# A change to a kernel

A Trainium2 kernel in Tile. Each change is traced through the code before it is run; then its result is given, and at the end why.

## The inputs

From the reference program:

~~~python
D_MODEL = 1024
BATCH = 1
SEQ = 256
DEPTH = 1
N_BRANCH = 4
BRANCH_W = D_MODEL // 2
DN_HEADS = 4
DN_DK = BRANCH_W // DN_HEADS
DN_DV = BRANCH_W // DN_HEADS
DN_CHUNK = 64
CONV_W = 4
GM_GROUPS = 4
GM_CH = BRANCH_W // GM_GROUPS
GM_CHUNK = 128
SW_HEADS = 8
SW_KV_HEADS = 2
SW_HD = BRANCH_W // SW_HEADS
SW_WINDOW = 128
SW_BLOCK = 128
MEM_LEN = 256
XM_HEADS = 4
XM_HD = BRANCH_W // XM_HEADS
EPS = 1e-6
NEG_INF = -1e30
IN_SPLITS = [
    3 * BRANCH_W,
    BRANCH_W,
    DN_HEADS,
    DN_HEADS,
    2 * BRANCH_W,
    BRANCH_W,
    SW_HEADS * SW_HD,
    SW_KV_HEADS * SW_HD,
    SW_KV_HEADS * SW_HD,
    BRANCH_W,
    XM_HEADS * XM_HD,
    BRANCH_W,
    N_BRANCH * D_MODEL,
]
D_IN = sum(IN_SPLITS)
DEPTH_2 = 2
N_MIXERS = 2
RMS_EPS = 1e-6
FFN_HIDDEN = 2816
Q_BLOCK = 128
NEG = -1e30
MLA_HEADS = 16
MLA_Q_LORA = 384
MLA_KV_LORA = 256
MLA_NOPE = 64
MLA_ROPE = 32
MLA_V = 64
ROPE_THETA = 10000.0
NSA_HEADS = 16
NSA_GROUPS = 4
NSA_QK = 64
NSA_V = 64
def setup_inputs(seed=0):
    out = dict(first_inputs(seed))
    for name, value in second_inputs(seed + 1).items():
        if name != "x":
            out[name + "_2"] = value
    return out
def setup_inputs(seed=0):
    import zlib
    import numpy as np
    out = dict(_drawn_inputs(seed))
    spreads = {}
    factors = {'norm_mem': 5.956,
     'sinks': 6.086,
     'ffn_norm_a_2': 8.0,
     'mix_norm_2': 8.0,
     'ffn_norm_b_2': 8.0,
     'final_norm_2': 32.648,
     'mla_q_norm_2': 8.0,
     'mla_kv_norm_2': 8.0,
     'nsa_cmp_pos_k_2': 22.44,
     'nsa_cmp_pos_v_2': 30.912,
     'rel_bias_2': 4.884}
    for name, (base, spread) in spreads.items():
        noise = np.random.default_rng([zlib.crc32(name.encode()), seed]).standard_normal(out[name].shape)
        drawn = base * np.exp(spread * noise) if base else spread * noise
        out[name] = __import__('jax').numpy.asarray(drawn.astype(out[name].dtype))
    for name, factor in factors.items():
        out[name] = (out[name] * factor).astype(out[name].dtype)
    return out
~~~

## The kernel

This version passes the check below. Parts that the changes do not touch are left out, as marked.

~~~python
import math
from contextlib import ExitStack
import numpy as np
import concourse.bass as bass
import concourse.tile as tile
from concourse import mybir
from concourse._compat import with_exitstack
F32 = mybir.dt.float32
F32R = mybir.dt.float32r
BF = mybir.dt.bfloat16
AF = mybir.ActivationFunctionType
OP = mybir.AluOpType
AX = mybir.AxisListType
P = 128
# ... lines 15 to 24 left out
def _const_table(names):
    at, cols = {}, []
    def put(name, a):
# ... lines 28 to 34 left out
        cols.append(a)
    i = np.arange(P)
    put("ident", np.eye(P))
    put("triu", i[:, None] <= i[None, :])
# ... lines 39 to 46 left out
    while b < P:
        same = (i[:, None] // (2 * b)) == (i[None, :] // (2 * b))
        lv.append(same & (i[:, None] % (2 * b) < b) & (i[None, :] % (2 * b) >= b))
# ... lines 50 to 66 left out
_TABLE, _AT = _const_table(("ident", "triu", "ones", "cos", "sin"))
_TABLE2, _AT2 = _const_table(("decay_mask", "zero", "causal", "slide_prev", "slide_own", "levels", "bucket"))
def bcast_rows(ap1d, n):
    return bass.AP(tensor=ap1d.tensor, offset=ap1d.offset, ap=[[0, P], [1, n]])
# ... lines 71 to 73 left out
def two_blocks_kernel(ctx: ExitStack, tc: tile.TileContext, a, cst_dram, cst2_dram, out):
    nc = tc.nc
    ve, sc, pe, gp = nc.vector, nc.scalar, nc.tensor, nc.gpsimd
    con = ctx.enter_context(tc.tile_pool(name="con", bufs=1))
# ... lines 78 to 81 left out
    dram = ctx.enter_context(tc.tile_pool(name="dram", bufs=1, space=bass.MemoryType.DRAM))
    def dbg(name, ap):
        if DEBUG is not None:
            d = nc.dram_tensor("dbg_" + name, [int(s) for s in ap.shape], F32, kind="ExternalOutput").ap()
            nc.sync.dma_start(d, ap)
            DEBUG.append("dbg_" + name)
    def acc():
        return psum.tile([P, 512], F32, name="acc", bufs=2)
    def tr():
        return psum.tile([P, 512], F32, name="tr", bufs=2)
# ... lines 92 to 106 left out
    pending, beside = [], []
    pace = [1]
    def drip():
        for _ in range(pace[0]):
            step()
    def step():
        f = pending.pop(0) if pending else None
        if f:
            f()
        elif beside:
            g = beside.pop(0)
            try:
                next(g)
                beside.append(g)
            except StopIteration:
                pass
    def idle(n):
        for _ in range(n):
            yield
    def flush():
        while pending:
            step()
    def launch(g):
        beside.append(g)
        return g
    def finish(g):
        while g in beside:
            step()
        flush()
    def until(cond):
        while not cond():
            assert pending or beside
# ... lines 139 to 147 left out
    def C(name, lo=0, hi=None):
        c0, c1 = _AT[name]
        return cst[:, c0 + lo:(c1 if hi is None else c0 + hi)]
    ident = C("ident")
# ... lines 152 to 173 left out
    def units(W, r0, nk, c0, n, far=False):
        per_unit = min(nk, 2048 // n)
        out_ = []
        for k0 in range(0, nk, per_unit):
            m = min(per_unit, nk - k0)
            h, l = unit(W, r0 + k0 * P, m, c0, n, far=far)
            out_.append([(h[:, k, :], l[:, k, :]) for k in range(m)])
        return out_
    def mm3(ps, ah, al, bh, bl, start, stop):
        pe.matmul(ps, ah, bh, start=start, stop=False)
        drip()
        pe.matmul(ps, ah, bl, start=False, stop=False)
        drip()
        pe.matmul(ps, al, bh, start=False, stop=stop)
# ... lines 188 to 202 left out
    class Product:
# ... lines 204 to 208 left out
        def run(self, t, u):
            k0 = sum(len(v) for v in self.us[:u])
            if t not in self.banks:
                self.banks[t] = [self.ps_of() for _ in self.segs]
# ... lines 213 to 236 left out
    def ts(x, nk, W, r0, c0, n, evac, ps_of=acc):
        pr = Product(x, nk, W, r0, c0, n, lambda t, g, p: evac(t, p), ps_of=ps_of)
        for t in range(2):
            for u in range(len(pr.us)):
                pr.run(t, u)
    def ws(x, nk, W, r0, c0, n, evac):
        w = 512 if nk <= 4 else 256
        for j0 in range(0, n, w):
            h, l = unit(W, r0, nk, c0 + j0, w)
            for j1 in range(0, w, 256):
                pv = acc().rearrange("p (j t) -> p j t", j=2)
                for j in range(2):
                    js = slice(j1 + j * P, j1 + (j + 1) * P)
                    for k in range(nk):
                        xh, xl = (v[:, k % v.shape[1], :] for v in x[k // x[0][0].shape[1]])
                        mm3(pv[:, j, :], h[:, k, js], l[:, k, js], xh, xl, k == 0, k == nk - 1)
                evac((j0 + j1) // P, 2, pv)
    def ws2(x, nk, W, r0, c0, n, into, evac=None, scale=None):
        w = 512 if nk <= 4 else 256
        for j0 in range(0, n, w):
            h, l = unit(W, r0, nk, c0 + j0, w)
            for j1 in range(0, w, 256):
                b = (j0 + j1) // P
                dst = into(b)
                for j in range(2):
                    js = slice(j1 + j * P, j1 + (j + 1) * P)
                    ps = acc()
                    for k in range(nk):
                        pair = x[k // x[0][0].shape[1]]
                        kk = k % pair[0].shape[1]
                        for part in ("hl" if k == 0 else "lh"):
                            if part == "h":
                                pe.matmul(ps, h[:, k, js], pair.both(kk), start=k == 0, stop=k == nk - 1)
                                drip()
                            else:
                                pe.matmul(ps[:, :T], l[:, k, js], pair[0][:, kk, :], start=False, stop=False)
                            drip()
                    d = dst[:, j, :]
                    if scale is None:
                        sc.copy(d, ps[:, T:])
                        ve.tensor_add(d, d, ps[:, :T])
                    else:
                        sc.activation(d, ps[:, T:], AF.Copy, scale=scale)
                        ve.scalar_tensor_tensor(d, ps[:, :T], scale, d, op0=OP.mult, op1=OP.add)
                if evac:
                    evac(b, 2, dst)
    def rstd(ss, eps, n=1):
        r = small.tile([P, n], F32, name=f"rstd{n}")
        gp.tensor_scalar(r, ss, eps, None, op0=OP.add)
        gp.tensor_tensor(r, r, nhalf[:, :n], op=OP.pow)
        return r
    def sumsq(src, dst, scale):
        n = src.shape[-1]
        junk = per.tile([P, 512], BF, name="junk", bufs=1)
        sc.activation(junk[:, :n], src, AF.Square, scale=scale, accum_out=dst)
    def rstd2(ss, eps):
        r = small.tile([P, 1], F32, name="rstd1")
        gp.tensor_scalar(r, ss[:, 0:1], ss[:, 1:2], eps, op0=OP.add, op1=OP.add)
        gp.tensor_tensor(r, r, nhalf[:, :1], op=OP.pow)
        return r
    def rstd_of(src, eps):
        ss = small.tile([P, 2], F32, name="ss2")
        for m in range(2):
# ... lines 300 to 313 stand in the diff
        per_pair = dst[0][0].shape[1]
        for b0 in range(0, nb, 4):
            w = min(4, nb - b0)
            def after(ps, b0=b0, w=w):
                pv = ps[:, :w * P].rearrange("p (b n) -> p b n", b=w)
                k = col0 + b0
                pair, k = dst[k // per_pair], k % per_pair
                h = pair[0][:, k:k + w, t * P:(t + 1) * P]
                l = pair[1][:, k:k + w, t * P:(t + 1) * P]
                sc.copy(h, pv)
                ve.tensor_sub(l, pv, f32(h))
            pending.extend(transposes(lambda b, b0=b0: src[:, (b0 + b) * P:(b0 + b + 1) * P], w, after))
        if wait is None:
            flush()
    def xpair():
        return [Pair(per.tile([P, 8, 2, T], F32R, name="xT", bufs=1))]
    def ypair():
        h = per.tile([P, 4, T], F32R, name="yTh", bufs=2)
        l = per.tile([P, 4, T], F32R, name="yTl", bufs=2)
        return (h, l)
    def gain(ap1d, n=D):
        g = per.tile([P, D], F32, name="gain", bufs=1)
        nc.sync.dma_start(g[:, :n], bcast_rows(ap1d, n))
        return g[:, :n]
    halves = [slice(0, 512), slice(512, 1024)]
    def norm_T(src, g, dst, t, wait=None):
        r = rstd_of([src[:, m] for m in halves], EPS)
        for i, m in enumerate(halves):
            xn = per.tile([P, 512], F32, name="xn", bufs=2)
            last = ve.scalar_tensor_tensor(xn, src[:, m], r, g[:, m], op0=OP.mult, op1=OP.mult)
            split_T(xn, 4, dst, t, 4 * i, wait if i == 0 or wait is None else 0)
        return last.ins
    class Normed:
        def __init__(self, ap1d):
            self.ap, self.x = ap1d, None
        def load(self):
            self.g = gain(self.ap)
        def __call__(self, t, lag=LAG_NORM):
            if self.x is None:
                self.x = xpair()
            flush()
            with tc.high_priority(offset=100):
                norm_T(res[:, t, :], self.g, self.x, t, lag)
    def silu2(dst, ps, ph):
        th = ph.tile([P, 512], F32, name="th", bufs=2)
        n = 1
        for s in ps.shape[1:]:
            n *= s
        thv = th[:, :n]
        if len(ps.shape) == 3:
            thv = thv.rearrange("p (a b) -> p a b", a=ps.shape[1])
        sc.activation(thv, ps, AF.Tanh, scale=0.5)
        ve.scalar_tensor_tensor(dst, thv, 1.0, ps, op0=OP.add, op1=OP.mult)
    def gelu2(dst, src, ph, w=512):
        n = src.shape[-1]
        q = ph.tile([P, w], F32, name="th", bufs=2)
        sc.activation(q[:, :n], src, AF.Square)
        ve.tensor_scalar(q[:, :n], q[:, :n], 0.044715, 1.0, op0=OP.mult, op1=OP.add)
        ve.tensor_mul(q[:, :n], q[:, :n], src)
        sc.activation(q[:, :n], q[:, :n], AF.Tanh, scale=math.sqrt(2.0 / math.pi))
        ve.scalar_tensor_tensor(dst, q[:, :n], 1.0, src, op0=OP.add, op1=OP.mult)
    identb = con.tile([P, P], BF)
    DECAY, CAUSAL, CAUSAL2, SLIDE = maskb[:, 0, :], maskb[:, 2, :], maskb[:, 1:3, :], maskb[:, 3:5, :]
    def attention(quads, mm, pool, evac, bufs=3, couples=(), twins=None):
        n = len(quads)
        pr, pT = {}, {}
        for i in range(n + 2):
# ... lines 381 to 387 stand in the diff
                def after(pt, i=i, nb=nb):
                    pT[i - 1] = pool.tile([P, 512], F32, name="pT", bufs=bufs)
                    evac(pT[i - 1][:, :nb * P], pt[:, :nb * P])
                pending.extend(transposes(lambda b: p[:, b * P:(b + 1) * P], nb, after))
                yield
            if i < n:
                while len(quads[i]) > 3 and not quads[i][3]():
                    yield
                if i not in pr:
# ... lines 397 to 408 stand in the diff
    def first(nxt):
        w_in = a["w_in"][0]
        px = ExitStack()
        ph = px.enter_context(tc.tile_pool(name="b1", bufs=1))
        mm, po = mixer_banks(px, ("mm", 2), ("po", 2))
        xT = xpair()
        def za_unit(k0, nk):
            h, l = unit(w_in, k0 * P, nk, 1536, 520, [slice(k, k + 1) for k in range(nk)])
            return [(h[:, k, :], l[:, k, :]) for k in range(nk)]
        psx = ExitStack()
        pst = psx.enter_context(tc.tile_pool(name="start", bufs=1))
        gain_pre = gain(a["norm_pre"][0])
        with tc.high_priority(offset=100):
            normed = norm_T(res[:, 0, :], gain_pre, xT, 0)
        with tc.issue_after(normed):
            us = [za_unit(0, 3)]
        nc.sync.dma_start(res[:, 1, :], a["x"][0, P:T, :])
        us += [za_unit(3, 3), za_unit(6, 2)]
        norm_T(res[:, 1, :], gain_pre, xT, 1, 16)
        nc.sync.dma_start(cst[:, P:], cst_dram[:, P:])
        ve.tensor_copy(identb, ident)
        mk = pst.tile([P, 5, P], F32)
        c0 = _AT2["decay_mask"][0]
        nc.sync.dma_start(mk, cst2_dram[:, c0:c0 + 5 * P].rearrange("p (m n) -> p m n", m=5))
        ve.tensor_copy(maskb, mk)
        psx.close()
        def hb(col):
            return col[:, :, None].to_broadcast([P, 4, P])
        def heads4(ap):
            return ap.rearrange("p (h n) -> p h n", h=4)
        y = {}
        def z_ws(name, c0):
            z = ph.tile([P, 4, T], F32, name="y_" + name)
            y[name] = z
            ws(xT, 8, w_in, 0, c0, 512, lambda j0, w, pv: silu2(z[:, j0:j0 + w, :], pv, ph))
        bl = ph.tile([P, 2, 8], F32)
        y["a"] = ph.tile([P, 2, 512], F32, name="y_a")
        def ev_za(t, g, p):
            if g == 0:
                silu2(y["a"][:, t, 0:256], p, ph)
            else:
                silu2(y["a"][:, t, 256:512], p[:, 0:256], ph)
                ve.tensor_copy(bl[:, t, :], p[:, 256:264])
        bk = iter((acc, acc, mm, mm))
        pr = Product(xT, 8, w_in, 0, 1536, 520, ev_za, segs=[(0, 256), (256, 520)], ps_of=lambda: next(bk)(), us=us)
        in_turns([(pr, u) for u in range(len(pr.us))])
        few = ph.tile([P, 104], F32)
        alog, dtb = few[:, 96:100], few[:, 100:104]
        nc.sync.dma_start(alog, bcast_rows(a["a_log"][0], 4))
        nc.sync.dma_start(dtb, bcast_rows(a["dt_bias"][0], 4))
        snk = ph.tile([P, 8], F32)
        nc.sync.dma_start(snk, bcast_rows(a["sinks"][0], 8))
        gmn = ph.tile([P, 512], F32)
        wsT = ph.tile([P, 4, P], F32)
        dnh = ph.tile([P, P], F32)
        cwT = ph.tile([P, 48], F32)
        spbT = ph.tile([P, 4], F32)
        with tc.tile_pool(name="b1_in", bufs=1) as pi:
            cw = pi.tile([48, P], F32)
            nc.sync.dma_start(cw, a["conv_w"][0].rearrange("k (j p) -> (k j) p", p=P))
            spb = pi.tile([4, P], F32)
            nc.sync.dma_start(spb, a["spatial_b"][0])
            dnn = pi.tile([P, P], F32)
            nc.sync.dma_start(dnn, bcast_rows(a["dn_norm"][0], P))
            spw = pi.tile([P, 4, P], F32)
            nc.sync.dma_start(spw, a["spatial_w"][0].rearrange("g p q -> p g q"))
            nc.sync.dma_start(gmn, bcast_rows(a["gm_norm"][0], 512))
            ps = tr()
            pe.transpose(ps[:, :48], cw, ident[:48, :48])
            ve.tensor_copy(cwT, ps[:, :48])
            ps = tr()
            pe.transpose(ps[:, :4], spb, ident[:4, :4])
            ve.tensor_copy(spbT, ps[:, :4])
            ps = tr()
            for g in range(4):
                pe.transpose(ps[:, g * P:(g + 1) * P], spw[:, g, :], ident)
            ve.tensor_mul(wsT, ps.rearrange("p (g n) -> p g n", g=4),
                          C("triu")[:, None, :].to_broadcast([P, 4, P]))
            ve.tensor_scalar(dnh, dnn, 0.5, None, op0=OP.mult)
        pdx = ExitStack()
        pd = pdx.enter_context(tc.tile_pool(name="dn", bufs=1))
        qk = pd.tile([P, 8, T], F32)
        v2 = pd.tile([P, 4, T], F32)
        pb = pdx.enter_context(tc.tile_pool(name="spatial", bufs=1))
        pc = pdx.enter_context(tc.tile_pool(name="conv", bufs=2))
        pi = pdx.enter_context(tc.tile_pool(name="inv", bufs=1))
        def mat(name, bufs=2):
            return pi.tile([P, 4, P], F32, name=name, bufs=bufs)
        def convolve(c):
            dst = v2 if c == 2 else qk[:, 4 * c:4 * c + 4]
            def ev(j0, w, pv):
                xpad = pc.tile([P, 2, T + 3], F32, name="xpad")
                gp.memset(xpad[:, :, 0:3], 0.0)
                with tc.high_priority(offset=400):
                    sc.copy(xpad[:, :, 3:3 + T], pv)
                for j in range(2):
                    ch = 4 * c + j0 + j
                    d = dst[:, j0 + j, :]
                    sc.activation(d, xpad[:, j, 0:T], AF.Copy, scale=cwT[:, ch:ch + 1])
                    for k in range(1, 4):
                        ve.scalar_tensor_tensor(d, xpad[:, j, k:k + T], cwT[:, 12 * k + ch:12 * k + ch + 1], d,
                                                op0=OP.mult, op1=OP.add)
                silu2(dst[:, j0:j0 + w, :], dst[:, j0:j0 + w, :], ph)
                if c < 2:
                    norms(c, j0)
            ws(xT, 8, w_in, 0, 512 * c, 512, ev)
        def norms(c, j0):
            sq = mat("Dm" if c else "Em").rearrange("p h n -> p (h n)")
            sc.activation(sq.rearrange("p (j t) -> p j t", j=2), qk[:, 4 * c + j0:4 * c + j0 + 2, :], AF.Square)
            box = []
            def one(i):
                if i == 0:
                    box.append(tr())
                pe.matmul(box[0][:, i:i + 1], sq[:, i * P:(i + 1) * P], C("ones", 0, 1), start=True, stop=True)
                if i == 3:
# ... lines 524 to 530 stand in the diff
        gcn = few[:, 72:80]
        egc, egc2, ks, ea = (few[:, 80 + 4 * i:84 + 4 * i] for i in range(4))
        q, k = qk[:, 0:4, :], qk[:, 4:8, :]
        E_of = {}
        def decays():
            sc.activation(be, bl[:, :, 0:4], AF.Tanh, scale=0.5)
            ve.tensor_scalar(be, be, 0.5, 0.5, op0=OP.mult, op1=OP.add)
            ve.tensor_add(u, bl[:, :, 4:8], dtb[:, None, :].to_broadcast([P, 2, 4]))
            ve.scalar_tensor_tensor(ab, u, -1.0, u, op0=OP.mult, op1=OP.max)
            sc.activation(ab, ab, AF.Exp, scale=-1.0)
            sc.activation(ab, ab, AF.Ln, bias=1.0)
            ve.scalar_tensor_tensor(u, u, 0.0, ab, op0=OP.max, op1=OP.add)
            sc.activation(ea, alog, AF.Exp)
            ve.scalar_tensor_tensor(gg, u, -1.0, ea[:, None, :].to_broadcast([P, 2, 4]), op0=OP.mult, op1=OP.mult)
            yield from idle(20)
            ps = tr()
            pe.matmul(ps[:, :8], C("triu"), gg.rearrange("p t h -> p (t h)"), start=True, stop=True)
            ve.tensor_scalar(gcn, ps[:, :8], -1.0, None, op0=OP.mult)
            sc.activation(egc, ps[:, 4:8], AF.Exp)
            ve.tensor_scalar(egc2, egc, 2.0, None, op0=OP.mult)
            dbg("gcn", gcn)
# ... lines 552 to 562 stand in the diff
                    sc.activation(E[:, h, :], ps[:, h * P:(h + 1) * P], AF.Exp, bias=gcn[:, 4 * t + h:4 * t + h + 1])
                if t == 0:
                    ve.tensor_add(ks, heads4(ps)[:, :, P - 1], gcn[:, 0:4])
# ... lines 566 to 574 stand in the diff
            lvl = pi.tile([P, 7 * P], BF)
            for i in (0, 3):
                w = (min(i + 4, 7) - i) * P
                lv = per.tile([P, 512], F32, name="xn", bufs=2)
                c0 = _AT2["levels"][0] + i * P
                nc.sync.dma_start(lv[:, :w], cst2_dram[:, c0:c0 + w])
                gp.tensor_copy(lvl[:, i * P:i * P + w], lv[:, :w])
            def level(n):
                return lvl[:, n * P:(n + 1) * P][:, None, :].to_broadcast([P, 4, P])
            AT, LT = [mat("At"), mat("At")], [mat("Lt"), mat("Lt")]
            ve.reciprocal(cc, ssq[:, 1])
            ve.tensor_mul(cc, cc, be)
            ve.tensor_scalar(hcc, cc, 0.5, None, op0=OP.mult)
            gp.tensor_tensor(inv_r.rearrange("p t h -> p (t h)"), ssq[:, 1].rearrange("p t h -> p (t h)"),
                             nhalf[:, 0:1].to_broadcast([P, 8]), op=OP.pow)
            ve.tensor_mul(inv_r, inv_r, ssq[:, 1])
            st = []
            for t in range(2):
                E = E_of[t]
                At, Lt = AT[t], LT[t]
# ... lines 595 to 603 stand in the diff
                                                op0=OP.mult, op1=OP.mult)
                Dm, Em = mat("Dm"), mat("Em")
                O = mat("Ob")
                ve.tensor_mul(O, Lt, level(0))
                ve.tensor_sub(Em, ident[:, None, :].to_broadcast([P, 4, P]), O)
                pending.extend(transposes(lambda h, Em=Em: Em[:, h, :], 4,
                                          lambda ps, Dm=Dm: ve.tensor_copy(Dm, heads4(ps))))
                st.append((Dm, Em))
            yield
            for lv in range(1, 7):
                b = 1 << lv
                Vs = []
                def first_half(ap):
                    return ap.rearrange("p h (m s c) -> p h m s c", s=2, c=b)[:, :, :, 0, :]
                def compact(ap):
                    return ap[:, 0:256].rearrange("p (h m c) -> p h m c", h=4, c=b)
                for t in range(2):
                    Dm, Em = st[t]
                    O = mat("Ob")
# ... lines 623 to 640 stand in the diff
                    yield
            while "v" not in convolved:
                yield
            vt = [mat("Lt"), mat("Lt")]
            kd = mat("V")
            for t in range(2):
                pending.extend(transposes(lambda h, t=t: v2[:, h, t * P:(t + 1) * P], 4,
                                          lambda ps, t=t: ve.tensor_mul(vt[t], heads4(ps), hb(inv_r[:, t, :]))))
            pending.extend(transposes(lambda h: k[:, h, 0:P], 4,
                                      lambda ps: ve.tensor_mul(kd, heads4(ps), hb(ks))))
            yield
            E0, E1 = st[0][1], st[1][1]
            U0 = mat("Ob")
            p = yield from per_head(lambda h: E0[:, h, :], lambda h: vt[0][:, h, :])
            ve.tensor_mul(U0, p, hb(hcc[:, 0, :]))
            yield
            S1 = mat("V")
            p = yield from per_head(lambda h: kd[:, h, :], lambda h: U0[:, h, :])
            sc.copy(S1, p)
            o0 = mat("Dm")
            p = yield from per_head(lambda h: AT[0][:, h, :], lambda h: U0[:, h, :])
            sc.copy(o0, p)
            yield
            U1 = mat("Ob")
            p = yield from per_head(lambda h: k[:, h, P:T], lambda h: S1[:, h, :])
            ve.tensor_mul(U1, p, hb(egc2))
            ve.tensor_sub(U1, vt[1], U1)
            yield
            V1 = mat("Ob")
            p = yield from per_head(lambda h: E1[:, h, :], lambda h: U1[:, h, :])
            ve.tensor_mul(V1, p, hb(hcc[:, 1, :]))
            o1 = mat("Dm")
            p = yield from per_head(lambda h: q[:, h, P:T], lambda h: S1[:, h, :])
            ve.tensor_mul(o1, p, hb(egc))
            yield
            p = yield from per_head(lambda h: AT[1][:, h, :], lambda h: V1[:, h, :])
            ve.tensor_add(o1, o1, p)
            yield
            for t, o in ((0, o0), (1, o1)):
                ss = small.tile([P, 4], F32, name="ss4")
                for h in range(4):
                    sumsq(o[:, h, :], ss[:, h:h + 1], 128.0 ** -0.5)
                ve.scalar_tensor_tensor(ss, ssq[:, 0, t, :], 128.0 * EPS, ss, op0=OP.mult, op1=OP.add)
                r = rstd(ss, 0.0, 4)
                yv = heads4(y["a"][:, t, :])
                ve.tensor_mul(o, o, hb(r))
                ve.tensor_mul(o, o, dnh[:, None, :].to_broadcast([P, 4, P]))
                ve.tensor_mul(yv, yv, o)
                yield
        convolved = set()
        dec = launch(decays())
        convolve(1)
        convolve(0)
        finish(dec)
        dn = launch(deltanet())
        pace[0] = 2
        convolve(2)
        convolved.add("v")
        y["b"] = ph.tile([P, 2, 512], F32, name="y_b")
        vn = pb.tile([P, 2, 512], F32)
        ts(xT, 8, w_in, 0, 2568, 512, lambda t, p: gelu2(vn[:, t, :], p, ph))
        ts(xT, 8, w_in, 0, 2056, 512, lambda t, p: gelu2(y["b"][:, t, :], p, ph))
        def spatial():
            for t in range(2):
                ss = small.tile([P, 1], F32, name="ss1")
                sumsq(vn[:, t, :], ss, 512.0 ** -0.5)
# ... lines 707 to 716 stand in the diff
                                            op0=OP.add, op1=OP.mult)
        sp = launch(spatial())
        z_ws("c", 4360)
        z_ws("m", 5384)
        def ev_zb(t, p):
            yb = y["b"][:, t, :]
            silu2(vn[:, t, :], p, ph)
            ve.scalar_tensor_tensor(yb, vn[:, t, :], 0.25, yb, op0=OP.mult, op1=OP.mult)
        finish(sp)
        ts(xT, 8, w_in, 0, 3080, 512, ev_zb)
        finish(dn)
        dbg("ya", y["a"])
        dbg("yb", y["b"])
        pdx.close()
        pace[0] = 2
        pb = px.enter_context(tc.tile_pool(name="attn1", bufs=1))
        qs = pb.tile([P, 4, T], F32)
        ksT = pb.tile([P, 2, 2, T], F32)
        gp.memset(ksT, 0.0)
        vs = pb.tile([P, 2, P], F32)
        mkT = pb.tile([P, 4, T], F32)
        mv = pb.tile([P, 2, 512], F32)
        xq = pb.tile([P, 4, T], F32)
        pqx = ExitStack()
        pq = pqx.enter_context(tc.tile_pool(name="mem", bufs=1))
        memx = pq.tile([P, 2, D], F32)
        for t in range(2):
            nc.sync.dma_start(memx[:, t, :], a["mem"][0, t * P:(t + 1) * P, :])
        g2 = gain(a["norm_mem"][0])
        mT = [ypair(), ypair()]
        norm_T(memx[:, 0, :], g2, mT, 0, 40)
        ws(xT, 8, w_in, 0, 3592, 512, lambda j0, w, pv: sc.copy(qs[:, j0:j0 + w, :], pv))
        norm_T(memx[:, 1, :], g2, mT, 1, 16)
        def ev_kv(t, p):
            kk = pb.tile([P, 2, 2, 64], F32, name="kk", bufs=2)
            sc.copy(kk, p[:, 0:P].rearrange("p (g n) -> p g n", g=2)[:, :, None, :].to_broadcast([P, 2, 2, 64]))
            sc.copy(vs[:, t, :], p[:, P:2 * P])
            pending.extend([None] * 6)
            def after(ps):
                for b in range(2):
                    bs = slice(64 * b, 64 * b + 64)
                    sc.copy(ksT[bs, :, b, t * P:(t + 1) * P], ps[bs, :T].rearrange("p (g n) -> p g n", g=2))
            pending.extend(transposes(lambda g: kk[:, g].rearrange("p a n -> p (a n)"), 2, after))
        ts(xT, 8, w_in, 0, 4104, 256, ev_kv)
        def scale_rows(p, nh, w, sm):
            rv = small.tile([P, 4], F32, name="rv4")
            ve.reciprocal(rv[:, :nh], sm[:, :nh])
            for i in range(nh):
                ve.tensor_scalar(p[:, i * w:(i + 1) * w], p[:, i * w:(i + 1) * w], rv[:, i:i + 1], None, op0=OP.mult)
        def gated(name, t, bank):
            yt = y[name][:, :, t * P:(t + 1) * P]
            ve.scalar_tensor_tensor(yt, heads4(bank), 0.5, yt, op0=OP.mult, op1=OP.mult)
        def sliding_quads():
            quads = []
            for t in range(2):
                nb = t + 1
                nh = 4 // nb
                w = nb * P
                box = {}
                for h0 in range(0, 8, nh):
                    def scores(s, t=t, w=w, nh=nh, h0=h0):
                        s = s.rearrange("p (i n) -> p i n", i=nh)
                        mask = SLIDE if t else CAUSAL
                        for i in range(0, nh, 2):
# ... lines 781 to 783 left out
                            for j in range(2):
                                pe.matmul(s[:, i + j, :], identb, mask, start=False, stop=j == 1)
# ... lines 786 to 801 left out
                    def values(pT, t=t, nb=nb, nh=nh, h0=h0, box=box):
                        if h0 == 0:
                            box[0] = po()
                        o = box[0]
                        for i0 in range(0, nh, 2):
                            k = (h0 + i0) // 2
                            kv = slice(64 * (k // 2), 64 * (k // 2) + 64)
                            for b in range(nb):
                                for j in range(2):
                                    pe.matmul(o[64 * j:64 * j + 64, k * P:(k + 1) * P], vs[:, b, kv],
                                              pT[:, ((i0 + j) * nb + b) * P:((i0 + j) * nb + b + 1) * P],
# ... lines 813 to 816 left out
                    quads.append((scores, softmax, values))
            return quads
# ... lines 819 to 826 left out
        def memory_quads():
            quads = []
            for t in range(2):
                box = {}
                for h0 in (0, 2):
# ... lines 832 to 844 left out
                    def values(pT, t=t, h0=h0, box=box):
                        if h0 == 0:
                            box[0] = po()
                        o = box[0]
                        for i in range(2):
                            h = h0 + i
                            for b in range(2):
                                pe.matmul(o[:, h * P:(h + 1) * P], mv[:, b, h * P:(h + 1) * P],
                                          pT[:, (i * 2 + b) * P:(i * 2 + b + 1) * P], start=b == 0, stop=b == 1)
# ... lines 854 to 856 left out
                    quads.append((scores, softmax, values))
            return quads
        memory = attention(memory_quads(), mm, pb, ve.tensor_copy, 2)
# ... lines 860 to 866 left out
        def split(src, dst):
            sc.copy(dst[0], src)
            ve.tensor_sub(dst[1], src, f32(dst[0]))
        for at, (br, name) in enumerate([(1, "b"), (2, "c"), (0, "a"), (3, "m")]):
# ... lines 871 to 881 left out
            for n in range(2):
# ... lines 883 to 885 left out
                if at == 3:
                    moT.append(ypair())
# ... lines 888 to 914 left out
        pr = Product(moT, 8, a["w_out"][0], 0, 0, D, ev, segs=[(0, 512), (512, 1024)], ps_of=lambda: next(banks)())
# ... lines 916 to 918 left out
    def ffn(i, which, xn, nxt, aside=None):
# ... lines 920 to 967 left out
        for c, (c0, n) in enumerate(chunks):
            hT = hidden(c0, n) if c else first_hidden(c0, n)
            if prev is not None and c < len(chunks) - 1:
# ... lines 971 to 974 left out
            elif prev is not None:
# ... lines 976 to 993 left out
    class AddOut:
# ... lines 995 to 997 left out
        def done(self, t, u, bank):
            w = bank.shape[1] // P
            pv = bank.rearrange("p (k n) -> p k n", k=w)
# ... lines 1001 to 1004 left out
        def __call__(self, banks, last):
# ... lines 1006 to 1011 left out
            pr = Product(self.oT, 8, self.W, 0, 0, D, ev, segs=[(0, 512), (512, 1024)], ps_of=lambda: next(b)(), us=us)
# ... lines 1013 to 1017 left out
    def mla(xn, nxt):
# ... lines 1019 to 1031 left out
        cos, sin = (C(s).rearrange("p (t n) -> p t n", t=2) for s in ("cos", "sin"))
# ... lines 1033 to 1039 left out
        def rope(x1, x2, o1, o2, t, nh):
            cb = cos[:, t, None, :].to_broadcast([P, nh, 16])
            sb = sin[:, t, None, :].to_broadcast([P, nh, 16])
# ... lines 1043 to 1061 left out
        pr = Product(xT, 8, w_in, 0, 0, 672, ev_in, segs=[(0, 384), (384, 672)], ps_of=lambda: next(b)())
# ... lines 1063 to 1067 left out
        def heads_T(src, dst, t, copy):
            pending.extend([None] * 4)
            pending.extend(transposes(
                lambda i: src[:, i, :], 4,
                lambda ps: copy(dst[:, :, t * P:(t + 1) * P], ps[:96].rearrange("p (h n) -> p h n", h=4)), 96))
        w_uk, w_uq = {}, {}
        def uk(c, t):
# ... lines 1075 to 1087 left out
            gp.tensor_copy(kc[:, :, 64:96], kr[:, t, None, :].to_broadcast([P, 4, 32]))
# ... lines 1089 to 1104 left out
        box = {}
        def quad(t, c, h0=0):
# ... lines 1107 to 1110 left out
            def scores(s):
                s = s.rearrange("p (i n) -> p i n", i=nh)
                for i in range(nh):
                    pe.matmul(s[:, i, :], qTs[c][:, h0 + i, t * P:(t + 1) * P], kTs[c][:, h0 + i, 0:w],
                              start=True, stop=False)
                    pe.matmul(s[:, i, :], identb, (CAUSAL2 if t else CAUSAL), start=False, stop=True)
# ... lines 1117 to 1129 left out
            def values(pT):
                if h0 == 0:
                    box[t, c] = po()
                ps = box[t, c]
                for i0 in range(0, nh, 2):
                    k = (h0 + i0) // 2
                    for b in range(nb):
                        for i in (i0, i0 + 1):
                            half = slice(64 * (i - i0), 64 * (i - i0) + 64)
                            pe.matmul(ps[half, k * P:(k + 1) * P], vts[c][:, b, h0 + i, :],
                                      pT[:, (i * nb + b) * P:(i * nb + b + 1) * P], start=b == 0, stop=b == nb - 1)
# ... lines 1141 to 1163 left out
    def rel_table():
        rx = ExitStack()
        pr = rx.enter_context(tc.tile_pool(name="rel", bufs=1))
# ... lines 1167 to 1171 left out
        ps = tr()
# ... lines 1173 to 1175 left out
        one = dram.tile([16, 384], F32)
        nc.sync.dma_start(one, vr)
        src = one[:, :]
        skew = dram.tile([P, 16, 384], F32)
        nc.sync.dma_start(skew, bass.AP(tensor=src.tensor, offset=src.offset, ap=[[0, P], [384, 16], [1, 384]]))
        rx.close()
        return skew
    def nsa(xn, nxt, skew):
# ... lines 1184 to 1186 left out
        twins = twin_banks(nx)
# ... lines 1188 to 1192 left out
        nc.sync.dma_start(Bt, bass.AP(tensor=sk.tensor, offset=sk.offset + 127, ap=[[16 * 384 - 1, P], [384, 16], [1, T]]))
# ... lines 1194 to 1203 left out
        pk = cx.enter_context(tc.tile_pool(name="cmp", bufs=1))
        c2s = [pk.tile([P, 4, T], F32, name=f"c2{i}") for i in range(2)]
        def ev_c(t, p):
            for which in range(2):
                kv_c = pk.tile([P, 4, 2, 64], F32, name="kv_c", bufs=2)
                sc.copy(kv_c, p[:, which * 256:(which + 1) * 256].rearrange("p (g n) -> p g n", g=4)[:, :, None, :]
                        .to_broadcast([P, 4, 2, 64]))
                def after(ps, c2=c2s[which]):
                    pv = ps.rearrange("p (g n) -> p g n", g=4)
                    sc.copy(c2[0:64, :, t * P:(t + 1) * P], pv[0:64])
                    if t == 0:
                        ve.tensor_copy(c2[64:128, :, 0:P - 1], pv[64:128, :, 1:P])
                    else:
                        ve.tensor_copy(c2[64:128, :, P - 1:T - 1], pv[64:128])
                pending.extend(transposes(lambda g, kv_c=kv_c: kv_c[:, g].rearrange("p a n -> p (a n)"), 4, after))
        vv["s"] = pn.tile([P, 2, 256], F32, name="vs")
        vv["w"] = pn.tile([P, 2, 256], F32, name="vw")
        def ev_keys(t, p, br):
            kk = pk.tile([P, 4, 2, 64], F32, name="kk", bufs=1)
            sc.copy(kk, p[:, 0:256].rearrange("p (g n) -> p g n", g=4)[:, :, None, :].to_broadcast([P, 4, 2, 64]))
            pending.extend([None] * 4)
            pending.extend(transposes(
# ... lines 1226 to 1237 left out
        early = twins()
        bs, bw = iter((acc, lambda: early[0])), iter((acc, lambda: early[1], wo1, po1))
        pr_s = Product(xT, 8, w_in, 0, 1536, 512, ev_s, ps_of=lambda: next(bs)())
        pr_w = Product(xT, 8, w_in, 0, 2048, 560, ev_w, segs=[(0, 256), (256, 560)], ps_of=lambda: next(bw)())
        in_turns([(pr_s, 0), (pr_s, 1), (pr_w, 0), (pr_w, 1), (pr_w, 2)])
        ts(xT, 8, w_in, 0, 1024, 512, ev_c)
        def compress():
            w2, posT = [], []
            for which in range(2):
                x = "kv"[which]
                w2.append(pk.tile([P, P], F32, name="w2" + x))
# ... lines 1249 to 1252 left out
                ps = tr()
                pe.transpose(ps[:, :16], pos, ident[:16, :16])
                posT.append(pk.tile([P, 16], F32, name="posT" + x))
                ve.tensor_copy(posT[which], ps[:, :16])
            yield from idle(4)
            hidden = po()
            for j0 in range(0, 16, 4):
                w1, fl = [], []
                for which in range(2):
                    x = "kv"[which]
                    w1.append(pk.tile([P, 4, P], F32, name="w1" + x, bufs=2))
# ... lines 1264 to 1266 left out
                    fl.append(f)
# ... lines 1268 to 1272 left out
                yield from idle(4)
# ... lines 1274 to 1283 left out
            yield from idle(16)
            ps = tr()
            pe.transpose(ps[:, :P], h2, ident)
# ... lines 1287 to 1290 left out
            ve.tensor_scalar(hd[:, :, :, 0:16],
                             ps[:, 64:P].rearrange("p (g n) -> p g n", g=4)[:, :, None, :].to_broadcast([P, 4, 4, 16]),
                             0.5, None, op0=OP.mult)
            yield from idle(8)
# ... lines 1295 to 1319 left out
        bank = {}
        def quad(t, hh, k, g, brs):
# ... lines 1322 to 1350 left out
            def values(pT):
                final = brs[-1] == 2 and g == 1 and k == 1
                region = slice((2 * g + k) * P, (2 * g + k + 1) * P)
                for x, bi in enumerate(brs):
                    for b in range(t + 1):
                        for i in range(2):
                            e = (i * n + x) * (t + 1) + b
                            pe.matmul(bank[t, hh][64 * i:64 * i + 64, region],
                                      vv[" sw"[bi]][:, b, (hh // 4 + g) * 64:(hh // 4 + g + 1) * 64],
                                      pT[:, e * P:(e + 1) * P],
                                      start=False, stop=final and x == n - 1 and b == t)
                        yield
                if final:
                    add_out.done(t, hh // 4, bank[t, hh])
                    done.add((t, hh))
            return scores, softmax, values, lambda: hh in ready
        def compressed(t, hh):
# ... lines 1368 to 1377 left out
            def softmax(s, p):
# ... lines 1379 to 1385 left out
                ve.tensor_sub(pcv, pcv, cm[:, :, None].to_broadcast([P, 8, nn]))
# ... lines 1387 to 1393 left out
                ve.tensor_mul(pcv, pcv, rv[:, :, None].to_broadcast([P, 8, nn]))
            def values(pT):
                bank[t, hh] = po()
                for g in range(2):
                    for k in range(2):
                        pe.matmul(bank[t, hh][:, (2 * g + k) * P:(2 * g + k + 1) * P],
                                  vbd[:, hh // 4 + g, k].rearrange("p a n -> p (a n)"), pT[:, g * P:(g + 1) * P],
# ... lines 1401 to 1403 left out
        def attend():
            quads, couples = [], set()
            for hh in (0, 8):
                for t in range(2):
                    quads.append(compressed(t, hh))
                    for brs in ([(1,), (2,)] if t else [(1, 2)]):
                        for g in range(2):
                            couples.add(len(quads))
                            quads += [quad(t, hh, k, g, brs) for k in range(2)]
            return attention(quads, None, pa, sc.copy, 4, couples, twins)
# ... lines 1414 to 1418 left out
        def twin(i):
            if not late:
                late.extend(twins())
# ... lines 1422 to 1448 left out
    ffn(0, "b", n2, n3, lambda: skew.append(rel_table()))
# ... lines 1450 to 1473 left out
def kernel(**inputs):
    from concourse.bass_utils import run_bass_kernel_spmd as _run
# ... lines 1476 to 1481 left out
~~~

## The check

Each version is built for the chip and then run in the instruction-level simulator with its race detector on. The run must end, and the outputs must be finite and agree with the reference within bounds. A version can fail by a data race, a semaphore race, a deadlock, NaN or inf, wrong values, a read of memory that it has not written, or a refusal by the build. The simulator fills memory that was never written with NaN and refuses most reads of bytes that still belong to an earlier tile. Tile gives a tile its slot at its first write; tiles of one tag take their slots in the order in which the code first writes them, while other ready work may be reordered; a deadlock over slots is found when the kernel is built.

## Change 1, to the kernel above

~~~diff
--- before.py
+++ after.py
@@ -300,14 +300,12 @@
             sumsq(src[m], ss[:, m:m + 1], 1.0 / 32.0)
         return rstd2(ss, eps)
     def transposes(src, n, after, m=P):
-        box = []
-        def one(b):
-            if b == 0:
-                box.append(tr())
-            pe.transpose(box[0][:m, b * P:(b + 1) * P], src(b), ident)
-            if b == n - 1:
-                after(box[0])
-        return [lambda b=b: one(b) for b in range(n)]
+        def all_():
+            bank = tr()
+            for b in range(n):
+                pe.transpose(bank[:m, b * P:(b + 1) * P], src(b), ident)
+            after(bank)
+        return [None] * (n - 1) + [all_]
     def split_T(src, nb, dst, t, col0=0, wait=None):
         if wait is not None:
             pending.extend([None] * wait)
@@ -381,7 +379,10 @@
             if 2 <= i:
                 while i - 2 not in pT:
                     yield
-                yield from quads[i - 2][2](pT.pop(i - 2))
+                yield from idle(3)
+                for _ in quads[i - 2][2](pT.pop(i - 2)):
+                    pass
+                yield
             if 1 <= i <= n:
                 p = pr.pop(i - 1)
                 nb = quads[i - 1][4] if len(quads[i - 1]) > 4 else 4
@@ -397,12 +398,11 @@
                     group = (i, i + 1) if i in couples else (i,)
                     banks = twins()[:len(group)] if twins else [mm()]
                     turns = zip(*[quads[g][0](s) for g, s in zip(group, banks)])
-                    while True:
-                        with tc.high_priority(offset=60 if twins else 0):
-                            more = next(turns, None)
-                        if more is None:
-                            break
-                        yield
+                    yield from idle(1)
+                    with tc.high_priority(offset=60 if twins else 0):
+                        for _ in turns:
+                            pass
+                    yield
                     for g, s in zip(group, banks):
                         pr[g] = pool.tile([P, 512], F32, name="pr", bufs=bufs)
                         quads[g][1](s, pr[g])
@@ -524,7 +524,7 @@
                     ve.tensor_scalar(ssq[:, c, :, j0:j0 + 2], box[0][:, 0:4].rearrange("p (j t) -> p t j", j=2),
                                      4.0 * EPS, None, op0=OP.add)
             pending.extend([None] * 8)
-            pending.extend([lambda i=i: one(i) for i in range(4)])
+            pending.extend([None] * 3 + [lambda: [one(i) for i in range(4)]])
         ssq = few[:, 0:16].rearrange("p (c t h) -> p c t h", c=2, t=2)
         be, cc, hcc, inv_r, gg, u, ab = (few[:, 16 + 8 * i:24 + 8 * i].rearrange("p (t h) -> p t h", t=2)
                                          for i in range(7))
@@ -552,11 +552,12 @@
             yield from idle(20)
             for t in range(2):
                 ps = po()
+                yield from idle(3)
+                pe.matmul(heads4(ps), identb, DECAY[:, None, :].to_broadcast([P, 4, P]), start=True, stop=False)
                 for h in range(4):
-                    o = ps[:, h * P:(h + 1) * P]
-                    pe.matmul(o, gg[:, t, h:h + 1].to_broadcast([P, P]), C("triu"), start=True, stop=False)
-                    pe.matmul(o, identb, DECAY, start=False, stop=True)
-                    yield
+                    pe.matmul(ps[:, h * P:(h + 1) * P], gg[:, t, h:h + 1].to_broadcast([P, P]), C("triu"),
+                              start=False, stop=h == 3)
+                yield
                 E = mat("V")
                 E_of[t] = E
                 for h in range(4):
@@ -566,9 +567,10 @@
                     sc.activation(ks, ks, AF.Exp)
         def per_head(lhs, rhs):
             p = po()
+            yield from idle(3)
             for h in range(4):
                 pe.matmul(p[:, h * P:(h + 1) * P], lhs(h), rhs(h), start=True, stop=True)
-                yield
+            yield
             return heads4(p)
         def deltanet():
             yield from idle(20)
@@ -595,9 +597,10 @@
                 sl = slice(t * P, (t + 1) * P)
                 for h0 in (0, 2):
                     pv = mm().rearrange("p (h m n) -> p h m n", h=2, m=2)
+                    yield
                     for h in (h0, h0 + 1):
                         pe.matmul(pv[:, h - h0], k[:, h, sl], qk[:, h:h + 5:4, sl], start=True, stop=True)
-                        yield
+                    yield
                     ve.tensor_mul(At[:, h0:h0 + 2], pv[:, :, 0, :], E[:, h0:h0 + 2])
                     for h in (h0, h0 + 1):
                         ve.scalar_tensor_tensor(Lt[:, h], pv[:, h - h0, 1, :], cc[:, t, h:h + 1], E[:, h],
@@ -623,18 +626,20 @@
                     ve.tensor_mul(O, LT[t], level(lv))
                     p = po()
                     pv, dv = compact(p), first_half(Dm)
+                    yield from idle(3)
                     for h in range(4):
                         pe.matmul(pv[:, h], O[:, h, :], dv[:, h], start=True, stop=True)
-                        yield
+                    yield
                     V = pi.tile([P, 4, 64], F32, name="Vc", bufs=2)
                     sc.copy(V.rearrange("p h n -> p (h n)"), p[:, 0:256])
                     Vs.append(V)
                 for t in range(2):
                     Dm, Em = st[t]
                     p = po()
+                    yield from idle(3)
                     for h in range(4):
                         pe.matmul(p[:, h * 64:(h + 1) * 64], Em[:, h, :], Vs[t][:, h, :], start=True, stop=True)
-                        yield
+                    yield
                     ve.tensor_sub(first_half(Dm), first_half(Dm), compact(p))
                     pending.extend(transposes(lambda h, Dm=Dm: Dm[:, h, :], 4,
                                               lambda ps, Em=Em: sc.copy(Em, heads4(ps))))
@@ -707,10 +712,11 @@
                 r = rstd(ss, 4.0 * EPS)
                 ve.scalar_tensor_tensor(vn[:, t, :], vn[:, t, :], r, gmn, op0=OP.mult, op1=OP.mult)
                 ps = mm()
+                yield from idle(3)
                 for g in range(4):
                     gs = slice(g * P, (g + 1) * P)
                     pe.matmul(ps[:, gs], wsT[:, g, :], vn[:, t, gs], start=True, stop=True)
-                    yield
+                yield
                 for g in range(4):
                     yb = y["b"][:, t, g * P:(g + 1) * P]
                     ve.scalar_tensor_tensor(yb, ps[:, g * P:(g + 1) * P], spbT[:, g:g + 1], yb,
~~~

### Trace

1. The diff, hunk by hunk.
 - `transposes`: n callables become `[None] * (n - 1) + [all_]`. The `tr()` bank (tag "tr", bufs 2) is taken, filled and evacuated in one callable.
 - `attention`, values: `idle(3)`, then the values generator is drained at once, then one yield.
 - `attention`, scores: `idle(1)`, then all of `turns` under one priority block, then a yield.
 - `norms`: four callables become three `None` and one list lambda.
 - `decays`: one matmul of `identb` against DECAY broadcast to four heads starts the bank; four gate matmuls accumulate, with `stop=h == 3`.
 - `per_head`: `idle(3)`, four matmuls, one yield.
 - `deltanet`: the same regrouping for the k/qk products and both halves of each level.
 - `spatial`: `idle(3)`, four matmuls, one yield.

2. What does a `None` in `pending` do? `step` reads `f = pending.pop(0) if pending else None`, then `if f: f()`, `elif beside:` `next(g)`. So a `None` advances a side generator, while a callable does not. With four callables per transpose, a generator that queued transposes could not resume until all of them had run, provided nothing but callables was queued. With `[None, None, None, all_]` it resumes three times before the transpose and its `after` are emitted. Every generator that queues a transpose and later reads its result must therefore be counted.

3. `transposes` by itself: `bank[:m, b * P:(b + 1) * P]` with n up to 4 fills 512 fp32 columns, one bank. `ident` and the sources are unchanged, and `after(bank)` comes at the same queue position as before. The bank is held for a shorter stretch. The callable itself closes; only the resumes let through by `None` matter.

4. `norms`: `box.append(tr())` at i == 0 and the evacuation at i == 3 still run in order inside the list. A list lambda is truthy, so `step` calls it. `finish(dec)` ends with `flush()` before `dn` is launched, so `ssq` is complete before `deltanet` reads it. This closes.

5. `decays`: does the wide start lose a sum? `start=True` on the DECAY product clears and overwrites 4 x 128 = 512 columns, which is one bank. The four gate matmuls with `start=False` then each add to their own 128 columns. The Trainium skill's PSUM page says a matmul without `first_mm` accumulates where the bit is set, and the wide matmul set it on every column. The moving operand is [128, 4, 128], 512 columns, the stated limit. The old code started each head separately; the sum per head is the same. This closes.

6. `attention`: `while i - 2 not in pT: yield` still guards the transposed probabilities, because `after` is what inserts the key. Extra resumes caused by `None` that find the key missing at that guard only spin in that loop. The draining loop runs the same values code without pauses. On the printed lines this closes.

7. `deltanet`, start of level 1. After both t, `Em` transposes feed `Dm`. For t = 0 the queue is N N N A0, and the resumes spent on the N's are t = 1's first matmuls, its h0 = 2 bank and the second matmuls; A0 then runs. The next resume queues N N N A1 and yields. The level's O, `po()` and `idle(3)` take the three N's, A1 runs, and the next resume issues the matmuls on `Dm` of t = 0. Both are written. This closes.

8. The level loop, second half. For t = 0: `pending.extend(transposes(...))` then `yield`. The N's go to t = 1's three idle yields; A0 runs, then t = 1's matmuls follow. For t = 1 the N's go to the next level's idle yields; A1 runs before its matmuls. `Em` is current at each next use. Here `idle(3)` matches one transpose of four blocks.

9. After level 6: `vt = [mat("Lt"), mat("Lt")]`, `kd = mat("V")`, then three sets of transposes are queued together, two into `vt` and one into `kd`, then `yield`. Does one `idle(3)` per `per_head` cover three sets? Take an empty queue when this point is reached, the generator having waited in `while "v" not in convolved`. The queue is N1 N2 N3 B0 N4 N5 N6 B1 N7 N8 N9 B2.
 - N1: `U0 = mat("Ob")`, `po()`, idle yield 1. N2 and N3: idle yields 2 and 3.
 - B0 writes `vt[0]`.
 - N4: four matmuls on `E0` and `vt[0]`, yield. This read is in order.
 - N5: `ve.tensor_mul(U0, p, hb(hcc[:, 0, :]))`, yield.
 - N6: `S1 = mat("V")`, `per_head`, `po()`, idle yield 1.
 - B1 writes `vt[1]`.
 - N7 and N8: idle yields 2 and 3.
 - N9: the matmuls with `lambda h: kd[:, h, :]` are issued.
 - B2, whose `after` is `ve.tensor_mul(kd, heads4(ps), hb(ks))`, comes only at the next step.
 So `kd` is read by TensorE before the code has emitted its only write.

10. Could another side generator take some of those `None` resumes? `sp = launch(spatial())` comes after `convolve(2)` and both `ts` calls, and `dec` was finished earlier. Only `dn` is in `beside` here if the point falls within those calls. `deltanet` needs about 137 resumes plus about a dozen callables to reach the wait. `convolve(2)` makes 32 `mm3` calls (2 x 2 x 8) at pace 2: 128 steps from the two printed drips, or 192 if the line after the third matmul, left out, is another drip. The body of `Product.run` is left out too, but its two `ts` calls cover 32 K-blocks before `sp` starts, against about a dozen steps needed.

11. The other case, 128 steps: "v" is already in `convolved` when level 6 ends. The queue then still begins N N N A1. The first N queues the three sets, leaving N N A1 N N N B0 and so on. The idle yields use N, N and, after A1, N; the next N issues matmuls on `vt[0]`, with one more N before B0. This order is worse: `vt[0]` itself is read before its write. Both timings fail.

12. What kind of fault is it? Dependencies are recorded as instructions are traced, so a read emitted ahead of the tile's first write has no writer to wait for. `kd` or `vt[0]` has not even received its slot through a first write. The bytes are either never written for that tile or those of the earlier "V" or "Lt" tiles. NaN or wrong values would be consequences of that read, and a build refusal of it is a lesser possibility.

13. `spatial` queues no transposes in the printed lines, and its `ps` matmuls precede the yield and evacuation. It closes. Later `per_head` calls read `AT`, `S1`, `U1` and `V1`, written directly before each call, so those close.

14. Forecast: the certain fault is the early read of `kd` (or `vt[0]`) caused by three stacked transpose sets against too few idle resumes. It follows from issue order in the code, not from chip timing. The expected first failure is a read of a tile not yet written.

Verdict before the run: it reads memory that it has not written, or goes out of bounds (chance of passing: 5 in 100).

### Result

The version read memory that it had not written, or went out of bounds.

~~~text
RuntimeError: Attempt to read data for sbuf tensor V_1183 (id: 137) accessed memory that's potentially conflicting with
  - V_425 (line 496, id: 57)
~~~

## Trying a fix

Step 9 found this fault: `V_1183` is likely `kd`, and `V_425` an earlier "V" tile of `mat`, line 496. A repair must hold `deltanet` until B2; a queued marker does so under both timings. `compress` likely has the same slip after `ev_c`, so it gets one too.

~~~diff
--- before.py
+++ after.py
@@ -654,5 +654,8 @@
             pending.extend(transposes(lambda h: k[:, h, 0:P], 4,
                                       lambda ps: ve.tensor_mul(kd, heads4(ps), hb(ks))))
-            yield
+            landed = []
+            pending.append(lambda: landed.append(True))
+            while not landed:
+                yield
             E0, E1 = st[0][1], st[1][1]
             U0 = mat("Ob")
@@ -1262,4 +1265,8 @@
                 ve.tensor_copy(posT[which], ps[:, :16])
             yield from idle(4)
+            landed = []
+            pending.append(lambda: landed.append(True))
+            while not landed:
+                yield
             hidden = po()
             for j0 in range(0, 16, 4):
~~~

`pending` is first in, first out, so each marker runs only after every transpose queued before it. `vt[0]`, `vt[1]` and `kd` are then written before `U0` and `S1` are computed, while the grouped matmuls stay. The markers add no tiles, but they shift when generators resume. The main risk is another reader, in a left-out line, that relied on callables holding it back, or a slot order changed by the shift; both weigh moderately. Chance of passing: 72 in 100.

The patched version read memory that it had not written, or went out of bounds.

~~~text
RuntimeError: Attempt to read data for sbuf tensor qT_5551 (id: 656) accessed memory that's potentially conflicting with
  - xq_1782 (line 748, id: 203)
~~~

### A second try, on top of the first

The `kd` fault is gone, but the first cause was too narrow. Now `qT_5551` is read before its write, over bytes last held by `xq_1782`, line 748. Step 2 names the root: `step` advances a generator on every `None`, and `transposes` now queues three of them before `all_`. `heads_T` used to give four such resumes ahead of its transposes; it gives seven. A `qT` is likely filled through `heads_T` or a like queue, and its reader, in `attention`, resumes during the added three. Which block it belongs to rests on left-out lines. The line that set this off is `return [None] * (n - 1) + [all_]`. A repair must keep the step count and hold every generator back, as the callables did. Callable fillers do this for every reader, so both markers can go.

~~~diff
--- before.py
+++ after.py
@@ -306,5 +306,5 @@
                 pe.transpose(bank[:m, b * P:(b + 1) * P], src(b), ident)
             after(bank)
-        return [None] * (n - 1) + [all_]
+        return [lambda: None] * (n - 1) + [all_]
     def split_T(src, nb, dst, t, col0=0, wait=None):
         if wait is not None:
@@ -654,8 +654,5 @@
             pending.extend(transposes(lambda h: k[:, h, 0:P], 4,
                                       lambda ps: ve.tensor_mul(kd, heads4(ps), hb(ks))))
-            landed = []
-            pending.append(lambda: landed.append(True))
-            while not landed:
-                yield
+            yield
             E0, E1 = st[0][1], st[1][1]
             U0 = mat("Ob")
@@ -1265,8 +1262,4 @@
                 ve.tensor_copy(posT[which], ps[:, :16])
             yield from idle(4)
-            landed = []
-            pending.append(lambda: landed.append(True))
-            while not landed:
-                yield
             hidden = po()
             for j0 in range(0, 16, 4):
~~~

A filler `lambda: None` is truthy, so `step` calls it and no side generator runs before `all_`. Every transpose set again takes n steps and blocks readers for all of them, so `kd`, `vt` and `qT` are written first. The grouped matmuls stay, with matching yield counts in the printed helpers. The remaining risk is the regrouped scores and values in `attention`, whose left-out yields may not match `idle(1)` and `idle(3)`, and a slot deadlock. Chance of passing: 82 in 100.

The patched version passed the check.

The run confirms that holding generators during the filler steps cures both reads; no run tested the fillers with the markers kept, and the patched version was not run on a chip. It gives up the three resumes per four-block set; the grouping stays. The `[None] * 3` in `norms` needs no mending, since `finish(dec)` guards `ssq`. "A repair must hold `deltanet` until B2" overstates: each read of `vt` or `kd` has to wait only for its own set. "A repair must keep the step count and hold every generator back" overstates too: a reader that waits until the `after` of its write has run, as `while i - 2 not in pT` does, is also safe. The `compress` marker and the `qT` reader were guesses at left-out lines.

## Why change 1 failed

The rule is in `step` and in Tile: a `None` falls through to `next(g)`, and a read emitted before a tile's only write has no writer to wait for. In the passing kernel the same readers were protected by real callables: each took a step without a resume, so a generator could not pass a queued transpose during those steps.

The second fault has the same rule and the same line. The two markers left the other readers with three more resumes per four-block transpose, and a reader of `qT` used them. That `qT` is filled through `heads_T` is inferred; the four `None` entries there stood already in the passing kernel. The last run shows that the added resumes were needed for the fault. The regrouped scores, which now issue all their reads in one resume, may have had a part in it, but with the fillers they pass.

A chip, not run, would be harmed: the emitted program multiplies bytes that do not yet hold `kd`, which gives a wrong `S1`; an early read of `qT` would likewise give wrong values.

The trace in hindsight. Step 9 decided the first fault, and its recount holds. Step 2 holds too, but no later step found the second fault: step 6 counts only the readers of `pT`, not what the scores read.

Step 10 is false in "about a dozen steps needed": 137 resumes plus 14 transpose callables make about 151, so 128 steps leave about 23. It also rests on the left-out line after the third matmul and the left-out body of `Product.run`. Step 13 is false for `AT`, `S1` and `V1` in "written directly before each call": `AT` is written in the first loop over t, many yields earlier, the `o0` products stand between the write of `S1` and its first read by `per_head`, and the products of `q` and `S1` stand between the write of `V1` and its read; its conclusion stands.

Step 11's order would read `vt[0]`, tag "Lt", first. The first message names a "V" tile, so step 9's order is the one that fits the run.

To carry over. When pauses in a cooperative queue change from callables to `None`, count every resume they grant against the position of each queued write, for every reader, and especially where several transposes are queued together before one reader.
